# A change to a kernel

A Trainium2 kernel in raw Bass. Each change is traced through the code before it is run; then its result is given, and at the end why.

## The inputs

From the reference program:

~~~python
D_MODEL = 1024
BATCH = 1
SEQ = 512
DEPTH = 2
EPS = 1e-6
N_EVEN = (DEPTH + 1) // 2
N_ODD = DEPTH // 2
A_WIDTH = D_MODEL // 2
A_GROUPS = 8
CONV_A_WIDTH = 31
B_WIDTH = D_MODEL // 2
B_HEADS = 4
B_HEAD_DIM = B_WIDTH // B_HEADS
CHUNK = 128
EVEN_IN = 2 * A_WIDTH + 2 * B_WIDTH
EVEN_MIX = A_WIDTH + B_WIDTH
C_WIDTH = D_MODEL
CONV_C_WIDTH = 3
ODD_IN = 3 * C_WIDTH
PEER_HEADS = 8
N_KEYS = 128
N_EXPERTS = N_KEYS * N_KEYS
D_KEY = 256
D_KEY_HALF = D_KEY // 2
PEER_TOPK = 16
PEER_CHUNK = 128
kernel_name = "hybrid_conv_gmlp_shortconv_peer_adaln"
_drawn_inputs = setup_inputs
def setup_inputs(seed: int = 0) -> dict:
    key = jax.random.key(seed)
    ks = jax.random.split(key, 32)
    f32 = jnp.float32
    nrm = lambda k, shape, s: jax.random.normal(k, shape, f32) * s
    D = D_MODEL
    return {
        "x": nrm(ks[0], (BATCH, SEQ, D), 1.0),
        "c": nrm(ks[1], (BATCH, D), 1.0),
        "mod_w": nrm(ks[2], (DEPTH, D, 6 * D), 0.5 * D ** -0.5),
        "mod_b": nrm(ks[3], (DEPTH, 6 * D), 0.02),
        "norm1_g": 1.0 + nrm(ks[4], (DEPTH, D), 0.02),
        "norm2_g": 1.0 + nrm(ks[5], (DEPTH, D), 0.02),
        "ev_w_in": nrm(ks[6], (N_EVEN, D, EVEN_IN), D ** -0.5),
        "ev_conv_w": nrm(ks[7], (N_EVEN, CONV_A_WIDTH, A_WIDTH), CONV_A_WIDTH ** -0.5),
        "ev_conv_b": nrm(ks[8], (N_EVEN, A_WIDTH), 0.02),
        "ev_cln_g": 1.0 + nrm(ks[9], (N_EVEN, A_WIDTH), 0.02),
        "ev_cln_b": nrm(ks[10], (N_EVEN, A_WIDTH), 0.02),
        "ev_gln_g": 1.0 + nrm(ks[11], (N_EVEN, B_WIDTH), 0.02),
        "ev_gln_b": nrm(ks[12], (N_EVEN, B_WIDTH), 0.02),
        "ev_ws": nrm(ks[13], (N_EVEN, B_HEADS, CHUNK, CHUNK), CHUNK ** -0.5),
        "ev_bs": nrm(ks[14], (N_EVEN, B_HEADS, CHUNK), 0.02),
        "ev_w_out": nrm(ks[15], (N_EVEN, EVEN_MIX, D), EVEN_MIX ** -0.5),
        "od_w_in": nrm(ks[16], (N_ODD, D, ODD_IN), D ** -0.5),
        "od_conv_w": nrm(ks[17], (N_ODD, CONV_C_WIDTH, C_WIDTH), CONV_C_WIDTH ** -0.5),
        "od_w_out": nrm(ks[18], (N_ODD, C_WIDTH, D), C_WIDTH ** -0.5),
        "pk_wq": nrm(ks[19], (DEPTH, D, PEER_HEADS * D_KEY), D ** -0.5),
        "pk_subkeys": nrm(ks[20], (DEPTH, 2, N_KEYS, D_KEY_HALF), D_KEY_HALF ** -0.5),
        "pk_u": nrm(ks[21], (DEPTH, N_EXPERTS, D), D ** -0.5),
        "pk_v": nrm(ks[22], (DEPTH, N_EXPERTS, D), 1.0),
        "final_g": 1.0 + nrm(ks[23], (D,), 0.02),
    }
def setup_inputs(seed=0):
    import zlib
    import numpy as np
    out = dict(_drawn_inputs(seed))
    spreads = {}
    factors = {'ev_cln_g': 3.003,
     'ev_cln_b': 3.17,
     'ev_gln_g': 3.475,
     'ev_gln_b': 3.734,
     'ev_bs': 3.338,
     'final_g': 2.901}
    for name, (base, spread) in spreads.items():
        noise = np.random.default_rng([zlib.crc32(name.encode()), seed]).standard_normal(out[name].shape)
        drawn = base * np.exp(spread * noise) if base else spread * noise
        out[name] = __import__('jax').numpy.asarray(drawn.astype(out[name].dtype))
    for name, factor in factors.items():
        out[name] = (out[name] * factor).astype(out[name].dtype)
    return out
~~~

## The kernel

This version passes the check below. Parts that the changes do not touch are left out, as marked.

~~~python
from contextlib import ExitStack
import numpy as np
import concourse.bass as bass
from concourse import mybir
F32 = mybir.dt.float32
F32R = mybir.dt.float32r
BF16 = mybir.dt.bfloat16
U32 = mybir.dt.uint32
I32 = mybir.dt.int32
ALU = mybir.AluOpType
ACT = mybir.ActivationFunctionType
AX_X = mybir.AxisListType.X
P = 128
D = 1024
KC = D // P
T = 512
EPS = 1e-6
AC = 512 // P
TAPS = 31
# ... lines 20 to 22 left out
TB = T // P
# ... lines 24 to 34 left out
EV_IN, EV_OUT, OD_IN, OD_OUT = 16, KC, 3 * KC, KC
Q_TILES, EXPERT_TILES = 2 * HEADS, NK
BASE = {}
EVAC = {}
_g = _b = 0
for _name, _n, _banked in [("ev_in", EV_IN, 1), ("ev_out", EV_OUT, 1), ("q0", Q_TILES, 1), ("u0", EXPERT_TILES, 1),
                           ("v0", EXPERT_TILES, 0), ("od_in", OD_IN, 1), ("od_out", OD_OUT, 1), ("q1", Q_TILES, 1),
                           ("u1", EXPERT_TILES, 1), ("v1", EXPERT_TILES, 0)]:
    BASE[_name], EVAC[_name] = _g, _b
    _g += _n
    _b += _n * _banked
# ... lines 46 to 51 stand in the diff
HALF = 64
DT = T - P
DB = TB - 1
SLOTS = HEADS * TOPK
GROUPS = DT // GROUP
U_RING = 6
V_RING = 8
# ... lines 59 to 62 left out
GROUP_TILE = TB * TILES_PER_BLOCK + RING
# ... lines 64 to 71 left out
TURN_AFTER = {16 * (b + 1) - 2: b for b in range(1, TB)}
# ... lines 73 to 77 left out
NFIRST, NCAND = OFFS[4], OFFS[-1]
# ... lines 79 to 87 left out
def build(nc, stream, u_rows, mod_rows, x_in, c_in, cols_in, sk_in, ws_in, bs_in, out, act_dram, gate_dram, x_dram):
    with ExitStack() as ctx:
# ... lines 90 to 93 left out
        ps = [ctx.enter_context(nc.psum_tensor(f"bank{i}", [P, 512], F32)) for i in range(6)]
        rows = ctx.enter_context(nc.psum_tensor("rows", [P, D], F32))
        ps += [rows[:, 0:512], rows[:, 512:D]]
        x = sb("x", [P, KC, T])
        h_hi = sb("h_hi", [P, KC, T], F32R)
        h_lo = sb("h_lo", [P, KC, T], F32R)
# ... lines 100 to 109 left out
        stat = act_words[:].rearrange("p (a b) -> p a b", a=4)
        mix_words = sb("mix_words", [P, 2 * AC * P])
        ws = mix_words[:, 0:AC * P].rearrange("p (a b) -> p a b", a=AC)
        bs = mix_words[:, AC * P:].rearrange("p (a b) -> p a b", a=AC)
# ... lines 114 to 152 left out
        ones = sb("ones", [P, P])
# ... lines 154 to 158 left out
        var_c = sb("var_c", [P, 2 * TB])
        root_c = sb("root_c", [P, 2 * TB])
        root_t = sb("root_t", [P, 2 * TB])
# ... lines 162 to 171 left out
        PAD = TAPS - 1
        z = part(0, 4, T)
        a_pad = part(2048, AC, T + PAD + 2)
        conv = part(4224, AC, T)
        v_c = part(6272, AC, T)
        u_c = part(8320, AC, T)
        v_tok = part(10368, AC, T)
# ... lines 179 to 185 stand in the diff
        y_slot = part(12416, 2, T)
        q = part(0, Q_TILES, T)
        work2 = part(2048, 2 * HEADS, NK)
        work2_0 = u_more[:].rearrange("p a (b c) -> p (a b) c", c=NK)
        pick = [part(4096, HEADS, NFIRST, HALF_K), part(4096 + HEADS * HALF_K * NFIRST, HEADS // 2, NCAND, HALF_K)]
        pick_oh = part(0, HEADS // 2 * NCAND * HALF_K // 2).bitcast(BF16)
        scores = part(8192, TB, 2 * HEADS, NK)
# ... lines 193 to 199 left out
        v_out = part(12288, TB, D)
# ... lines 201 to 212 left out
        names = ("inputs late_inputs c_in consts ws_ready mod_a_done mod_g_prod mod_b_done c_rows "
                 "c_ready mod_ready hi_ready lo_ready tile_done bank_done evac hh_ready hl_ready x_ready "
                 "sq_ready ssum diag_ready inv_ready t_ready glu_done act_chain dve_chain pool_chain tap "
# ... lines 216 to 219 left out
        S = {n: sem(n) for n in names}
        def col(name, i):
            return cols[:, COLS[name] + i:COLS[name] + i + 1]
# ... lines 223 to 225 left out
        def glu_in(c, which):
            return (z, z_more)[c // 2][:, 2 * (c % 2) + which, :]
# ... lines 228 to 245 left out
        def _(sp):
# ... lines 247 to 263 left out
            sp.dma_start(ws, ws_in).then_inc(S["late_inputs"], 16)
            sp.dma_start(bs, bs_in).then_inc(S["late_inputs"], 16)
# ... lines 266 to 336 left out
        def _(pool):
            nc.gpsimd.memset(ones[:], 1.0)
# ... lines 339 to 343 left out
            def make_lo(grp, s):
                pool.wait_ge(S["hi_ready"], grp * RING + s + 1)
                nc.gpsimd.tensor_tensor(lo_of(grp, s), w_raw[:, s, :], hi_of(grp, s).bitcast(F32), ALU.subtract
# ... lines 347 to 351 left out
            nc.gpsimd.affine_select(out=ws, in_=ws, compare_op=ALU.is_ge, fill=0.0, base=0,
                                    pattern=[[0, AC], [1, P]], channel_multiplier=-1).then_inc(S["ws_ready"], 1)
            nc.gpsimd.tensor_copy(ident_r[:], ident[:]).then_inc(S["ident_ready"], 1)
            mixer_out = BASE["ev_out"] // RING
            for g in range(RING, EV_IN):
                make_lo(g // RING, g % RING)
                m = g - MOD_G_LAG
                if 0 <= m < MOD_G:
                    tile = mod_b_ring[m % MOD_B_RING]
                    pool.wait_ge(mod_b_ld[m % MOD_B_RING], 16 * (m // MOD_B_RING + 1))
# ... lines 362 to 371 stand in the diff
                    for s in range(RING):
                        make_lo(i, s)
            def lo_behind_residual(l):
                grp, n = BASE[f"q{l}"] // RING, RESIDUAL[l]
                pool.wait_ge(S["x_ready"], XR[n] - 1)
                make_lo(grp, 0)
                pool.wait_ge(S["diag_ready"], ROOTS_BEFORE[n] + 1)
                make_lo(grp, 1)
                pool.wait_ge(S["hl_ready"], HR[n] + KC)
                make_lo(grp, 2)
                make_lo(grp, 3)
            def lo_pair(name):
                for s in range(RING):
                    if name == "od_out" and s == 2:
                        pool.wait_ge(S["z_free"], KC)
                    make_lo(BASE[name] // RING, s)
# ... lines 388 to 407 left out
            for l in range(2):
# ... lines 409 to 439 left out
                pool.wait_ge(S["lo_ready"], BASE[f"v{l}"] + EXPERT_TILES)
        @block.scalar
        def _(act):
            chain = [0]
            def link(ins):
                chain[0] += 1
                ins.then_inc(S["act_chain"], 1)
                act.wait_ge(S["act_chain"], chain[0])
            def make_hi(grp, s, first=False, last_user=2):
# ... lines 449 to 452 left out
                nc.scalar.activation(hi_of(grp, s), w_raw[:, s, :], ACT.Copy).then_inc(S["hi_ready"], 1)
            def make_third_hi(name):
                make_hi(BASE[name] // RING, 2, name == "ev_in", last_user=4)
            def evacuate(grp, s, dst, func, bank, **kw):
                act.wait_ge(S["tile_done"], grp * RING + s + 1)
                nc.scalar.activation(dst, ps[bank][:], func, **kw).then_inc(S["evac"], 1)
            def step(g, dst, func, **kw):
                evacuate(g // RING, g % RING, dst, func, g % 2, **kw)
                if g not in PAIRS:
                    make_hi(g // RING, g % RING + 2)
            def square(k):
                nc.scalar.activation(sq[:, k, :], x[:, k, :], ACT.Square).then_inc(S["sq_ready"], 1)
            def norm_act(n, shift):
# ... lines 466 to 474 left out
                for k in range(KC):
                    act.wait_ge(S["t_ready"], n * KC + k + 1)
                    nc.scalar.activation(h_hi[:, k, :], sq[:, k, :], ACT.Identity, bias=shift(k)
                                         ).then_inc(S["hh_ready"], 1)
            def ln_squares(m, src):
                for c in range(AC):
                    act.wait_ge(S["centred"], m * AC + c + 1)
                    nc.scalar.activation(ln_sq[m][:, c, :], src[:, c, :], ACT.Square).then_inc(S["ln_sqd"], 1)
            def residual_act(name, l):
                base, had = BASE[name], XR[{"ev_out": 0, "od_out": 2}[name]]
                for k in range(KC):
                    step(base + k, y_slot[:, k % 2, :], ACT.Identity, scale=modc(l, 2, k))
                    if k:
                        act.wait_ge(S["x_ready"], had + k)
                        square(k - 1)
                act.wait_ge(S["x_ready"], had + KC)
                square(KC - 1)
            def peer_act(l):
# ... lines 493 to 495 left out
                for grp in range(TB * 4):
                    act.wait_ge(S["sc_mm"], l * TB * 4 + grp + 1)
# ... lines 498 to 502 left out
                def prod_hi(grp, s, head=False):
# ... lines 504 to 507 left out
                    nc.scalar.activation(product(h_hi, s), prod[:, s % 2, :].rearrange("p (m t) -> p m t", t=P),
                                         ACT.Copy).then_inc(S["ph_ready"], 1)
                def first_prod_hi():
                    prod_hi(0, 0, True)
                    act.wait_ge(S["dot"], (l + 1) * SLOTS)
                    nc.scalar.activation(dots[:], dots[:], ACT.Gelu).then_inc(S["dot_act"], 1)
                def u_high(j):
# ... lines 515 to 517 left out
                    nc.scalar.activation(u_hi(j), w_raw[:, j % RING, :], ACT.Copy).then_inc(S["hi_ready"], 1)
                def expert_step(j):
# ... lines 520 to 525 left out
                    nc.scalar.activation(act_ring[:, s, :], ps[s % 2][:, 0:DT], ACT.Gelu).then_inc(S["evac"], 1)
                    act.wait_ge(S["evac"], EVAC[f"u{l}"] + j + 1)
# ... lines 528 to 533 left out
                for j in range(GROUP_TILE):
                    if j in EXP_AHEAD:
                        act.wait_ge(S["exp_in"], l * TB + EXP_AHEAD[j] + 1)
# ... lines 537 to 581 left out
                for m, n in ((0, 0), (2, 0), (0, 1), (2, 1)):
                    if (m, n) == (DB - 1, 1):
                        act.wait_ge(S["tile_done"], BASE[f"v{l}"] + EXPERT_TILES)
                    else:
                        act.wait_ge(S["bank_done"], l * (2 * DB - 1) + n * DB + m + 1)
                    nc.scalar.copy(v_out[:, 1 + m, n * 512:(n + 1) * 512], ps[out_bank(m, n)][:]
# ... lines 588 to 593 left out
            nc.scalar.activation(c_row[:], c_row[:], ACT.Silu).then_inc(S["c_ready"], 1)
            act.wait_ge(S["c_ready"], 1)
            nc.scalar.copy(rows[:], c_row[:]).then_inc(S["c_rows"], 1)
            act.wait_ge(S["inputs"], 16 * N_INPUTS)
            nc.scalar.activation(c_col[:], cols[:, COLS["c"]:COLS["c"] + KC], ACT.Silu).then_inc(S["c_col_ready"], 1)
            for k in range(KC):
                square(k)
# ... lines 601 to 607 stand in the diff
                elif g < 3 * AC:
                    step(g, v_c[:, g - 2 * AC, :], ACT.Gelu)
                else:
                    step(g, u_c[:, g - 3 * AC, :], ACT.Gelu)
                if g == 2 * AC:
                    for n, tap in enumerate(PE_TAPS):
                        nc.scalar.activation(tap_diag[:, n, :], ident[:], ACT.Identity,
                                             scale=col("conv_w", (AC - 1) * TAPS + tap)).then_inc(S["tap_diag"], 1)
                m = g - MOD_G_LAG
                if 0 <= m < MOD_G:
                    act.wait_ge(S["mod_g_prod"], m + 1)
# ... lines 619 to 644 stand in the diff
            norm_act(1, lambda k: modc(0, 3, k))
            peer_act(0)
            norm_act(2, lambda k: modc(1, 0, k))
            nc.scalar.copy(rows[:], c_row[:]).then_inc(S["c_rows"], 1)
            for c in range(KC):
                g = BASE["od_in"] + 3 * c
                if c >= 1:
                    act.wait_ge(S["z_free"], c)
                for w in range(3):
                    evacuate((g + w) // RING, (g + w) % RING, zc[:, w, :], ACT.Copy, (g + w) % 2)
                    if g + w not in PAIRS:
                        make_hi((g + w) // RING, (g + w) % RING + 2)
            make_third_hi("od_out")
            for c in range(KC):
                act.wait_ge(S["z_free"], c + 1)
                nc.scalar.activation(h_hi[:, c, :], y_c[:, c, :], ACT.Copy).then_inc(S["hh_ready"], 1)
# ... lines 661 to 665 left out
        def _(dve):
            chain = [0]
            def link(ins, plus=0):
                chain[0] += 1
                ins.then_inc(S["dve_chain"], 1)
                dve.wait_ge(S["dve_chain"], plus + chain[0])
            V = nc.vector
            def take_diagonal(m, bank, width):
                for b in range(TB):
                    ins = V.scalar_tensor_tensor(out=stat[:, 2 + m, b * P:(b + 1) * P],
                                                 in0=ps[bank][:, b * P:(b + 1) * P], scalar=1.0 / width, in1=ident[:],
                                                 op0=ALU.mult, op1=ALU.mult,
# ... lines 678 to 685 stand in the diff
                for _ in range(3):
# ... lines 687 to 693 stand in the diff
                    ins.then_inc(S["diag_ready"], 1)
# ... lines 695 to 701 stand in the diff
                    dve.wait_ge(S["inv_ready"], ROOTS_BEFORE[n] + 1)
                for k in range(KC + 2):
                    if k < KC and n:
                        V.scalar_tensor_tensor(out=sq[:, k, :], in0=x[:, k, :], scalar=gain_col(k),
                                               in1=ps[5][:], op0=ALU.mult, op1=ALU.mult
                                               ).then_inc(S["t_ready"] if shift else S["out_ready"], 1)
                    if k >= 2 and shift:
                        c = k - 2
                        dve.wait_ge(S["hh_ready"], HR[n] + c + 1)
                        V.scalar_tensor_tensor(out=h_lo[:, c, :], in0=sq[:, c, :], scalar=shift(c),
                                               in1=h_hi[:, c, :].bitcast(F32), op0=ALU.add, op1=ALU.subtract
# ... lines 713 to 722 stand in the diff
                    V.scalar_tensor_tensor(out=src[:, c, :], in0=src[:, c, :], scalar=col(gain_name, c),
                                           in1=ps[ln_bank[m]][:], op0=ALU.mult, op1=ALU.mult
                                           ).then_inc(S["scaled"], 1)
            def mod_row_sum(w, c, dst):
                return V.scalar_tensor_tensor(out=w, in0=w, scalar=1.0, in1=c, op0=ALU.mult, op1=ALU.mult,
# ... lines 728 to 732 left out
            def residual_dve(name, n):
                for k in range(KC):
                    if name == "ev_out":
# ... lines 736 to 738 left out
                    dve.wait_ge(S["evac"], EVAC[name] + k + 1)
                    V.tensor_tensor(x[:, k, :], x[:, k, :], y_slot[:, k % 2, :], ALU.add).then_inc(S["x_ready"], 1)
                    if 2 <= k < KC - 1:
                        add_square(n, k - 1)
                if name == "ev_out":
                    mod_b(MOD_G + 2 * KC - 1)
            def add_square(n, k):
                had = RESIDUAL.index(n) * (KC - 3)
                dve.wait_ge(S["sq_ready"], n * KC + k + 1)
                if k > 1:
                    dve.wait_ge(S["sq_sum"], had + k - 1)
                V.tensor_tensor(sq[:, 0, :], sq[:, 0, :], sq[:, k, :], ALU.add).then_inc(S["sq_sum"], 1)
            def peer_dve(l):
                def dot(n):
                    r = n % U_RING
                    dve.wait_ge(u_ld[r], 16 * (l * len(range(r, SLOTS, U_RING)) + n // U_RING + 1))
                    V.scalar_tensor_tensor(out=u_row(n), in0=u_row(n), scalar=1.0, in1=rows[:], op0=ALU.mult,
                                           op1=ALU.mult, accum_out=dots[:, n:n + 1]).then_inc(S["dot"], 1)
# ... lines 757 to 768 left out
                def retrieve(b, fetched):
# ... lines 770 to 775 left out
                    dve.wait_ge(S["sc_ev"], (l * TB + b + 1) * 4)
# ... lines 777 to 794 left out
                    sums = cand_both.rearrange("p v (h n) -> p (v h) n", n=NCAND)
# ... lines 796 to 819 left out
                    V.tensor_tensor(best_v[:], best_v[:], gate_z.unsqueeze(2).to_broadcast([P, HEADS, TOPK]),
                                    ALU.subtract).then_inc(S["exp_in"], 1)
                    stop_for_dots(b, 2)
                    if b == 0:
                        dve.wait_ge(S["sc_ev"], (l + 1) * TB * 4)
                    def picked(heads, ranks, n, done):
# ... lines 826 to 831 left out
                        dve.wait_ge(S["topk"], b * PICK_STEPS + (l * TB * PICK_STEPS + done + 1))
                        V.tensor_tensor(t, at_rank, code[:, heads, 0:n].unsqueeze(3).to_broadcast([P, nh, n, nr]),
                                        ALU.mult).then_inc(S["topk"], 1)
                        dve.wait_ge(S["topk"], b * PICK_STEPS + (l * TB * PICK_STEPS + done + 2))
                        V.tensor_reduce(best_e[:, heads, ranks], t.rearrange("p h n r -> p h r n"), AX_X, ALU.add
                                        ).then_inc(S["topk"], 1)
                        dve.wait_ge(S["topk"], b * PICK_STEPS + (l * TB * PICK_STEPS + done + 3))
# ... lines 839 to 849 left out
                    dve.wait_ge(S["exp_out"], b + (l * TB + 1))
# ... lines 851 to 862 left out
                    V.tensor_tensor(gate[:], gate[:], gate_z.unsqueeze(2).to_broadcast([P, HEADS, TOPK]),
                                    ALU.mult).then_inc(S["tr_read"], 1)
# ... lines 865 to 880 left out
                def one_hots(g):
# ... lines 882 to 890 left out
                    V.tensor_tensor(oh_j[:, s, :, :, :, :], oh_c.unsqueeze(1).to_broadcast([P, 3, PAIR, NK, 2]),
                                    of_group(gate_p, g), ALU.mult).then_inc(S["oh_ready"], 1)
# ... lines 893 to 917 left out
                def prod_lo(grp, s):
                    grp, s = grp + s // RING, s % RING
                    dve.wait_ge(S["ph_ready"], grp * RING + (l * EXPERT_TILES + s + 1))
                    V.tensor_tensor(product(h_lo, s), prod[:, s % 2, :].rearrange("p (m t) -> p m t", t=P),
                                    product(h_hi, s).bitcast(F32), ALU.subtract).then_inc(S["pl_ready"], 1)
# ... lines 923 to 934 left out
                V.tensor_tensor(dots[:], dots[:], gate_0[:], ALU.mult).then_inc(S["weight"], 1)
                w_low(0, 1)
                prod_lo(0, 1)
                dve.wait_ge(S["weight"], l + 1)
# ... lines 939 to 945 left out
                def axpy(n, at=0):
                    s, had = n % V_RING, (l * SLOTS + n) // V_RING
                    dve.wait_ge(v_ld[s], at * (16 // V_RING) + (had + 1) * 16)
                    if not isinstance(at, int):
                        weight = dots[:, bass.ds(at + n, 1)]
                    else:
                        weight = dots[:, n:n + 1]
                        if n == 0:
                            V.tensor_scalar(rows[:], v_row_ring[:, s, :], weight, None, ALU.mult).then_inc(S["axpy"], 1)
                            return
                    dve.wait_ge(S["axpy"], at + (l * SLOTS + n))
                    V.scalar_tensor_tensor(out=rows[:], in0=v_row_ring[:, s, :], scalar=weight, in1=rows[:],
                                           op0=ALU.mult, op1=ALU.add).then_inc(S["axpy"], 1)
# ... lines 959 to 984 left out
            def norm_gain(n):
# ... lines 986 to 988 left out
                return V.scalar_tensor_tensor(out=gain[:, n, :], in0=mod[:, at:at + KC], scalar=1.0,
                                              in1=cols[:, name:name + KC], op0=ALU.add, op1=ALU.mult)
# ... lines 991 to 995 left out
            V.tensor_copy(iota_2[:], iota_i[:].unsqueeze(2).to_broadcast([P, P, 2]))
            V.tensor_copy(iota_r[:], iota_i[:, 0:NCAND].unsqueeze(2).to_broadcast([P, NCAND, HALF_K]))
# ... lines 998 to 1004 left out
            link(norm_gain(0))
# ... lines 1006 to 1008 left out
            for k in range(KC):
                V.scalar_tensor_tensor(out=sq[:, k, :], in0=x[:, k, :], scalar=gain[:, 0, k:k + 1], in1=ps[5][:],
                                       op0=ALU.mult, op1=ALU.mult).then_inc(S["t_ready"], 1)
# ... lines 1012 to 1015 left out
            add_bias(PE_MODS.stop, KC - PE_MODS.stop, mod[:, PE_MODS.stop:KC])
            dve.wait_ge(S["shift_mm"], N_PE_MODS)
            add_bias(PE_MODS.start, N_PE_MODS, ps[4][:, 0:N_PE_MODS])
            dve.sem_inc(S["mod_ready"], 1)
# ... lines 1020 to 1043 stand in the diff
                    dve.wait_ge(S["tap_mm"], 1)
# ... lines 1045 to 1079 stand in the diff
            add_bias(MOD_A + MOD_G, MOD_B - MOD_G, mod[:, MOD_A + MOD_G:MOD_A + MOD_B])
            norm_gain(1).then_inc(S["mod_ready"], 1)
            dve.wait_ge(S["mod_ready"], 3)
            norm_dve(1, lambda k: gain[:, 1, k:k + 1], lambda k: modc(0, 3, k))
# ... lines 1084 to 1091 left out
            dve.wait_ge(S["hl_ready"], HR[2] + KC)
            link(V.memset(m_pad[:, :, 0:2], 0.0))
            dve.wait_ge(S["c_rows"], 3)
            for c in range(KC):
# ... lines 1096 to 1098 left out
                dve.wait_ge(S["evac"], EVAC["od_in"] + 3 * c + 3)
                link(V.tensor_tensor(m_pad[:, m, 2:2 + T], zc[:, 0, :], zc[:, 1, :], ALU.mult))
                link(V.tensor_scalar(y_c[:, c, :], m_pad[:, m, 0:T], col("od_conv_w", 3 * c), None, ALU.mult))
                for k in (1, 2):
                    link(V.scalar_tensor_tensor(out=y_c[:, c, :], in0=m_pad[:, m, k:k + T],
                                                scalar=col("od_conv_w", 3 * c + k), in1=y_c[:, c, :],
                                                op0=ALU.mult, op1=ALU.add))
                V.tensor_tensor(y_c[:, c, :], y_c[:, c, :], zc[:, 2, :], ALU.mult).then_inc(S["z_free"], 1)
            dve.wait_ge(S["z_free"], KC)
            for c in range(KC):
                dve.wait_ge(S["hh_ready"], 3 * KC + KC + c + 1)
                V.tensor_tensor(h_lo[:, c, :], y_c[:, c, :], h_hi[:, c, :].bitcast(F32), ALU.subtract
                                ).then_inc(S["hl_ready"], 1)
# ... lines 1112 to 1118 left out
            norm_dve(4, lambda k: col("final_g", k), None)
        @block.tensor
        def _(pe):
            MM = nc.tensor.matmul
# ... lines 1123 to 1125 left out
            def project(grp, s, banked=None):
                operands_ready(grp, s)
                pe.wait_ge(S["evac"], banked - 1)
                o = ps[s % 2][:]
                for k in range(KC):
                    hi = w_hi[:, s % 2, k * P:(k + 1) * P]
                    lo = w_lo[:, s % 2, k * P:(k + 1) * P]
                    MM(o, hi, h_hi[:, k, :], start=(k == 0), stop=False)
# ... lines 1134 to 1155 stand in the diff
                first_projections(g, b, operand)
                for s in range(2, RING):
                    project(g, s, b + s)
# ... lines 1159 to 1167 stand in the diff
                MM(ps[5][:], ones[:], sq[:, 0, :], start=True, stop=False)
                pe.wait_ge(S["sq_ready"], n * KC + KC - 1)
                MM(ps[5][:], ones[:], sq[:, KC - 2, :], start=False, stop=False)
                pe.wait_ge(S["sq_ready"], (n + 1) * KC)
                MM(ps[5][:], ones[:], sq[:, KC - 1, :], start=False, stop=True).then_inc(S["ssum"], 1)
                spread_roots(ROOTS_BEFORE[n], 5)
            def square_sum(n, k):
                pe.wait_ge(S["sq_ready"], n * KC + k + 1)
                ins = MM(ps[5][:], ones[:], sq[:, k, :], start=(k == 0), stop=(k == KC - 1))
                if k == KC - 1:
                    ins.then_inc(S["ssum"], 1)
                    spread_roots(ROOTS_BEFORE[n], 5)
            def spread_roots(done, bank, m=0):
                pe.wait_ge(S["diag_ready"], done + 1)
                for b in range(TB):
                    ins = MM(ps[bank][:, b * P:(b + 1) * P], ones[:], stat[:, m, b * P:(b + 1) * P],
                             start=True, stop=True)
                ins.then_inc(S["inv_ready"], 1)
# ... lines 1186 to 1196 stand in the diff
                for grp in range(TB * 4):
                    b = grp // 4
                    if grp >= 2:
                        pe.wait_ge(S["sc_ev"], l * TB * 4 + grp - 1)
                    for w in range(4):
                        hp = 4 * (grp % 4) + w
                        ins = MM(ps[2 + grp % 2][:, w * NK:(w + 1) * NK], q[:, hp, b * P:(b + 1) * P],
# ... lines 1204 to 1207 left out
                for k in range(KC):
                    o = ps[6 + k // 4][:, (k % 4) * P:(k % 4 + 1) * P]
                    MM(o, h_hi[:, k, 0:P], ident_r[:], start=True, stop=False)
                    ins = MM(o, h_lo[:, k, 0:P], ident_r[:], start=False, stop=True)
                ins.then_inc(S["ht_ready"], 1)
                first, banked = BASE[f"u{l}"], EVAC[f"u{l}"]
                def experts(j):
                    pe.wait_ge(S["hi_ready"], first + j + 1)
                    pe.wait_ge(S["lo_ready"], first + j + 1)
                    pe.wait_ge(S["evac"], banked + j - 1)
                    o = ps[j % 2][:, 0:DT]
                    for k in range(KC):
                        hi = u_hi(j)[:, k * P:(k + 1) * P]
                        lo = u_lo(j)[:, k * P:(k + 1) * P]
                        MM(o, hi, h_hi[:, k, P:T], start=(k == 0), stop=False)
                        MM(o, lo, h_hi[:, k, P:T], start=False, stop=False)
                        ins = MM(o, hi, h_lo[:, k, P:T], start=False, stop=(k == KC - 1))
# ... lines 1225 to 1250 left out
                def accumulate(grp, s, start, stop):
# ... lines 1252 to 1254 left out
                    order = [(m, n) for m in range(DB) for n in range(2)]
                    if stop:
                        order = [(m, n) for n in range(2) for m in range(DB)]
                    for m, n in order:
                        p_hi = product(h_hi, s)[:, m, :]
                        p_lo = product(h_lo, s)[:, m, :]
                        hi = w_hi[:, s % 2, n * 512:(n + 1) * 512]
                        lo = w_lo[:, s % 2, n * 512:(n + 1) * 512]
                        o = ps[out_bank(m, n)][:]
                        if start and out_bank(m, n) < 2:
                            pe.wait_ge(S["evac"], banked + EXPERT_TILES - 1 + out_bank(m, n))
                        MM(o, p_hi, hi, start=start, stop=False)
                        MM(o, p_lo, hi, start=False, stop=False)
                        ins = MM(o, p_hi, lo, start=False, stop=stop)
                        if stop and (m, n) != order[-1]:
# ... lines 1270 to 1279 left out
                for k in range(KC):
                    pe.wait_ge(S[f"half{k // 4}"], (l + 1) * TB)
                    if k == KC - 1:
                        pe.wait_ge(S["x_ready"], XR[2 + 2 * l] - KC + 1)
                    for b in range(TB):
# ... lines 1285 to 1291 left out
            for n in range(N_PE_MODS):
                i = KC + PE_MODS.start + n
                pe.wait_ge(mod_a_ld[i % MOD_A_RING], 16 * (i // MOD_A_RING + 1))
                for k in range(KC):
                    ins = MM(ps[4][:, n:n + 1], mod_a_ring[:, i % MOD_A_RING, k * P:(k + 1) * P], c_col[:, k:k + 1],
# ... lines 1297 to 1335 stand in the diff
            projections_and_squares("od_out", 4, 3)
            peer_pe(1)
            sum_squares(4)
N_INPUTS = 2
# ... lines 1340 to 1346 stand in the diff
XR = [0, KC, 2 * KC, 3 * KC, 4 * KC]
HR = [0, 2 * KC, 3 * KC, 5 * KC, 6 * KC]
def kernel(**inputs):
    import concourse.bacc as bacc
    from concourse.bass_utils import run_bass_kernel_spmd
    a = {n: np.asarray(v) for n, v in inputs.items()}
    def tiles(w, order=None):
        t = w.reshape(KC, P, -1, P).transpose(2, 1, 0, 3)
        return t if order is None else t[order]
# ... lines 1356 to 1406 left out
~~~

## The check

Each version is built for the chip and then run in the instruction-level simulator with its race detector on. The run must end, and the outputs must be finite and agree with the reference within bounds. A version can fail by a data race, a semaphore race, a deadlock, NaN or inf, wrong values, a read of memory that it has not written, or a refusal by the build. The simulator fills memory that was never written with NaN and refuses most reads of bytes that still belong to an earlier tile. The race detector takes semaphore waits and drains, with what follows from them, as order. Queue order serves between TensorE's matmuls and transposes, except in the row-tile case below; on another engine it does not order a compute instruction's write after an earlier compute instruction's read, whatever the distance. It also counts as data races, when nothing orders them, two engines on one PSUM bank and 32-partition quadrant, reads included; two matmuls from different row tiles of one tiling mode into one bank and quadrant; and two Pool instructions in which different Q7 cores both read or both write the same 16 partitions, the cores being counted from each operand's start partition. A wait on an engine's compute instruction covers its earlier compute instructions. Most reads of SBUF or PSUM bytes last written under another tensor's name are refused, padding included.

## Change 1, to the kernel above

~~~diff
--- before.py
+++ after.py
@@ -46,6 +46,8 @@
 TILES = _g
 RING = 4
 assert all(b % RING == 0 for b in BASE.values())
+OUT_ORDER = (4, 5, 0, 1, 2, 3, 6, 7)
+OUT_AHEAD = 2
 PAIRS = [BASE[n] for n in ("ev_in", "ev_out", "q0", "od_in", "od_out", "q1")]
 TILES_PER_BLOCK = 16
 GROUP = 8
@@ -179,7 +181,9 @@
         tap_diag = part(10368, len(PE_TAPS), P)
         z_more = part(12416, 4, T)
         ln_sq = [z, part(2048, AC, T)]
-        ln_bank = [4, 5]
+        ln_bank, sq_bank = [4, 5], [2, 3]
+        def v_bank(c):
+            return (2, 4)[c % 2]
         zc = part(0, 4, T)
         m_pad = part(2048, 2, T + 4)
         y_c = part(4096, KC, T)
@@ -362,10 +366,10 @@
                     nc.gpsimd.tensor_tensor(tile, tile, c_row[:], ALU.mult).then_inc(S["mod_g_prod"], 1)
             for s in range(RING):
                 if s == 2:
-                    for c in range(AC):
+                    for c in range(OUT_AHEAD):
                         pool.wait_ge(S["hh_ready"], KC + c + 1)
-                        nc.gpsimd.tensor_tensor(h_lo[:, c, :], conv[:, c, :], h_hi[:, c, :].bitcast(F32), ALU.subtract
-                                                ).then_inc(S["hl_ready"], 1)
+                        nc.gpsimd.tensor_tensor(h_lo[:, AC + c, :], u_c[:, c, :], h_hi[:, AC + c, :].bitcast(F32),
+                                                ALU.subtract).then_inc(S["hl_ready"], 1)
                 make_lo(mixer_out, s)
             def lo_to(at, end):
                 with pool.Fori(at, end) as i:
@@ -601,7 +605,7 @@
             make_hi(0, 0, True)
             make_hi(0, 1, True)
             norm_act(0, lambda k: modc(0, 0, k))
-            for g in range(EV_IN):
+            for g in range(EV_IN - 1):
                 c, which = g // 2, g % 2
                 if c < AC:
                     step(g, glu_in(c, which), (ACT.Copy, ACT.Sigmoid)[which])
@@ -619,26 +623,30 @@
                     tile = mod_b_ring[m % MOD_B_RING]
                     nc.scalar.activation(tile, tile, ACT.Copy, accum_out=mod[:, MOD_A + m:MOD_A + m + 1]
                                          ).then_inc(S["mod_b_done"], 1)
-                if g == EV_IN - 2:
+                if g == 3 * AC:
                     ln_squares(0, v_c)
-            make_third_hi("ev_out")
-            ln_squares(1, conv)
+            def gated_hi(c):
+                act.wait_ge(S["bout"], c + 1)
+                nc.scalar.activation(h_hi[:, AC + c, :], u_c[:, c, :], ACT.Copy).then_inc(S["hh_ready"], 1)
             for c in range(AC):
                 act.wait_ge(S["scaled"], c + 1)
                 nc.scalar.activation(v_c[:, c, :], v_c[:, c, :], ACT.Identity, bias=col("gln_b", c)
                                      ).then_inc(S["ln_out"], 1)
             for c in range(AC):
                 act.wait_ge(S["v_tr"], c + 1)
-                nc.scalar.copy(v_tok[:, c, :], ps[2 + c % 2][:]).then_inc(S["v_tok_ready"], 1)
+                nc.scalar.copy(v_tok[:, c, :], ps[v_bank(c)][:]).then_inc(S["v_tok_ready"], 1)
+            step(EV_IN - 1, u_c[:, AC - 1, :], ACT.Gelu)
+            make_third_hi("ev_out")
+            ln_squares(1, conv)
+            for c in range(OUT_AHEAD):
+                gated_hi(c)
             for c in range(AC):
                 act.wait_ge(S["scaled"], AC + c + 1)
-                ins = nc.scalar.activation(conv[:, c, :], conv[:, c, :], ACT.Silu, bias=col("cln_b", c))
-            link(ins)
-            for c in range(AC):
-                nc.scalar.activation(h_hi[:, c, :], conv[:, c, :], ACT.Copy).then_inc(S["hh_ready"], 1)
-            for c in range(AC):
-                act.wait_ge(S["bout"], c + 1)
-                nc.scalar.activation(h_hi[:, AC + c, :], u_c[:, c, :], ACT.Copy).then_inc(S["hh_ready"], 1)
+                nc.scalar.activation(h_hi[:, c, :], conv[:, c, :], ACT.Silu, bias=col("cln_b", c))
+                nc.scalar.activation(conv[:, c, :], conv[:, c, :], ACT.Silu, bias=col("cln_b", c)
+                                     ).then_inc(S["hh_ready"], 1)
+            for c in range(OUT_AHEAD, AC):
+                gated_hi(c)
             nc.scalar.copy(rows[:], c_row[:]).then_inc(S["c_rows"], 1)
             act.wait_ge(S["mod_ready"], 2)
             residual_act("ev_out", 0)
@@ -678,8 +686,8 @@
                                                  accum_out=var_c[:, m * TB + b:m * TB + b + 1])
                 return ins
             def inverse_roots(norms):
-                n = norms * TB
-                v, r, t = var_c[:, 0:n], root_c[:, 0:n], root_t[:, 0:n]
+                cols_of = slice(norms.start * TB, norms.stop * TB)
+                v, r, t = var_c[:, cols_of], root_c[:, cols_of], root_t[:, cols_of]
                 link(V.tensor_scalar(v, v, EPS, None, ALU.add))
                 link(V.tensor_scalar(r.bitcast(I32), v.bitcast(I32), 1, None, ALU.logical_shift_right))
                 link(V.tensor_scalar(r.bitcast(I32), r.bitcast(I32), -1.0, float(0x5F3759DF), ALU.mult, ALU.add))
@@ -687,7 +695,7 @@
                     link(V.tensor_tensor(t, r, r, ALU.mult))
                     link(V.scalar_tensor_tensor(out=t, in0=t, scalar=-0.5, in1=v, op0=ALU.mult, op1=ALU.mult))
                     link(V.scalar_tensor_tensor(out=r, in0=t, scalar=1.5, in1=r, op0=ALU.add, op1=ALU.mult))
-                for m in range(norms):
+                for m in norms:
                     for b in range(TB):
                         ins = V.tensor_scalar(stat[:, m, b * P:(b + 1) * P], ident[:],
                                               root_c[:, m * TB + b:m * TB + b + 1], None, ALU.mult)
@@ -695,7 +703,7 @@
             def norm_root(n):
                 dve.wait_ge(S["ssum"], n + 1)
                 link(take_diagonal(0, 5, D))
-                inverse_roots(1)
+                inverse_roots(range(1))
             def norm_dve(n, gain_col, shift):
                 if n:
                     norm_root(n)
@@ -713,10 +721,13 @@
                                                ).then_inc(S["hl_ready"], 1)
             def ln_centre(m, src):
                 dve.wait_ge(S["ln_mm"], 2 * m + 1)
-                link(V.tensor_scalar(stat[:, m, :], ps[ln_bank[m]][:], 1.0 / (AC * P), None, ALU.mult))
                 for c in range(AC):
-                    V.tensor_tensor(src[:, c, :], src[:, c, :], stat[:, m, :], ALU.subtract
-                                    ).then_inc(S["centred"], 1)
+                    V.scalar_tensor_tensor(out=src[:, c, :], in0=ps[ln_bank[m]][:], scalar=-1.0 / (AC * P),
+                                           in1=src[:, c, :], op0=ALU.mult, op1=ALU.add).then_inc(S["centred"], 1)
+            def ln_root(m):
+                dve.wait_ge(S["ln_mm"], 2 * m + 2)
+                link(take_diagonal(m, sq_bank[m], AC * P))
+                inverse_roots(range(m, m + 1))
             def ln_scale(m, src, gain_name):
                 dve.wait_ge(S["inv_ready"], ROOTS_BEFORE[1] - 2 + m + 1)
                 for c in range(AC):
@@ -1020,24 +1031,31 @@
             norm_dve(0, None, lambda k: modc(0, 0, k))
             dve.wait_ge(S["hl_ready"], KC)
             link(V.memset(a_pad[:, :, 0:PAD], 0.0))
-            def convolve(c):
-                dve.wait_ge(S["evac"], 2 * c + 2)
-                V.tensor_tensor(a_pad[:, c, PAD:PAD + T], glu_in(c, 0), glu_in(c, 1), ALU.mult
-                                ).then_inc(S["glu_done"], 1)
-                dve.wait_ge(S["glu_done"], c + 1)
+            def taps_of(c):
+                return [tap for tap in range(TAPS) if c < AC - 1 or tap not in PE_TAPS]
+            def conv_taps(c, start, stop):
                 sums = (ps[6][:], ps[7][:])
-                V.tensor_scalar(sums[0], a_pad[:, c, 0:T], col("conv_w", c * TAPS), col("conv_b", c),
-                                ALU.mult, ALU.add).then_inc(S["tap"], 1)
-                V.tensor_scalar(sums[1], a_pad[:, c, 1:1 + T], col("conv_w", c * TAPS + 1), None,
-                                ALU.mult).then_inc(S["tap"], 1)
-                taps = [tap for tap in range(TAPS) if c < AC - 1 or tap not in PE_TAPS]
-                for n, tap in enumerate(taps[2:], 2):
+                for n in range(start, stop):
+                    tap = taps_of(c)[n]
+                    weight = col("conv_w", c * TAPS + tap)
+                    if n == 0:
+                        dve.wait_ge(S["evac"], 2 * c + 2)
+                        V.tensor_tensor(a_pad[:, c, PAD:PAD + T], glu_in(c, 0), glu_in(c, 1), ALU.mult
+                                        ).then_inc(S["glu_done"], 1)
+                        dve.wait_ge(S["glu_done"], c + 1)
+                        V.tensor_scalar(sums[0], a_pad[:, c, 0:T], weight, col("conv_b", c), ALU.mult, ALU.add
+                                        ).then_inc(S["tap"], 1)
+                        continue
+                    if n == 1:
+                        V.tensor_scalar(sums[1], a_pad[:, c, 1:1 + T], weight, None, ALU.mult).then_inc(S["tap"], 1)
+                        continue
                     dve.wait_ge(S["tap"], c * TAPS + n - 1)
                     V.scalar_tensor_tensor(out=sums[tap % 2] if tap < TAPS - 1 else conv[:, c, :],
-                                           in0=a_pad[:, c, tap:tap + T],
-                                           scalar=col("conv_w", c * TAPS + tap), in1=sums[tap % 2],
+                                           in0=a_pad[:, c, tap:tap + T], scalar=weight, in1=sums[tap % 2],
                                            op0=ALU.mult, op1=ALU.add).then_inc(S["tap"], 1)
-                dve.wait_ge(S["tap"], c * TAPS + len(taps))
+                if stop < len(taps_of(c)):
+                    return
+                dve.wait_ge(S["tap"], c * TAPS + stop)
                 ins = V.tensor_tensor(conv[:, c, :], conv[:, c, :], sums[1], ALU.add)
                 if c == AC - 1:
                     link(ins)
@@ -1045,35 +1063,44 @@
                     ins = V.tensor_tensor(conv[:, c, :], conv[:, c, :], ps[3][:], ALU.add)
                 ins.then_inc(S["conv_done"], 1)
                 dve.wait_ge(S["conv_done"], c + 1)
-            for c in range(AC):
-                if c == AC - 1:
-                    ln_centre(0, v_c)
-                convolve(c)
+            def add_mixed(c):
+                dve.wait_ge(S["mixed"], c + 1)
+                V.tensor_tensor(z[:, c % 2, :].rearrange("p (n t) -> p n t", t=P),
+                                ps[v_bank(c)][:].rearrange("p (n t) -> p n t", t=P),
+                                bs[:, c:c + 1, :].to_broadcast([P, T // P, P]), ALU.add).then_inc(S["mixed_read"], 1)
+            def gate_by_mixed(c):
+                dve.wait_ge(S["mixed_read"], c + 1)
+                V.tensor_tensor(u_c[:, c, :], u_c[:, c, :], z[:, c % 2, :], ALU.mult).then_inc(S["bout"], 1)
+            last_block = AC - 1
+            for c in range(last_block):
+                conv_taps(c, 0, TAPS)
+            conv_taps(last_block, 0, 8)
+            ln_centre(0, v_c)
+            conv_taps(last_block, 8, 15)
+            ln_root(0)
+            conv_taps(last_block, 15, 17)
+            ln_scale(0, v_c, "gln_g")
+            conv_taps(last_block, 17, TAPS - len(PE_TAPS))
             ln_centre(1, conv)
-            dve.wait_ge(S["centred"], 2 * AC)
-            for m in range(2):
-                dve.wait_ge(S["ln_mm"], 2 * m + 2)
-                ins = take_diagonal(m, ln_bank[m], AC * P)
-            link(ins)
-            inverse_roots(2)
-            ln_scale(0, v_c, "gln_g")
-            ln_scale(1, conv, "cln_g")
             dve.wait_ge(S["mod_b_done"], MOD_G)
             add_bias(MOD_A, MOD_G, mod[:, MOD_A:MOD_A + MOD_G])
             dve.sem_inc(S["mod_ready"], 1)
             dve.wait_ge(S["ws_ready"], 1)
-            for c in range(AC):
-                dve.wait_ge(S["mixed"], c + 1)
-                V.tensor_tensor(z[:, c % 2, :].rearrange("p (n t) -> p n t", t=P),
-                                ps[6 + c % 2][:].rearrange("p (n t) -> p n t", t=P),
-                                bs[:, c:c + 1, :].to_broadcast([P, T // P, P]), ALU.add).then_inc(S["mixed_read"], 1)
-                dve.wait_ge(S["mixed_read"], c + 1)
-                V.tensor_tensor(u_c[:, c, :], u_c[:, c, :], z[:, c % 2, :], ALU.mult).then_inc(S["bout"], 1)
-            dve.wait_ge(S["hl_ready"], KC + AC)
-            for c in range(AC, KC):
-                dve.wait_ge(S["hh_ready"], KC + c + 1)
-                V.tensor_tensor(h_lo[:, c, :], u_c[:, c - AC, :], h_hi[:, c, :].bitcast(F32), ALU.subtract
-                                ).then_inc(S["hl_ready"], 1)
+            dve.wait_ge(S["evac"], EV_IN)
+            for c in range(OUT_AHEAD):
+                add_mixed(c)
+                gate_by_mixed(c)
+            ln_root(1)
+            ln_scale(1, conv, "cln_g")
+            for c in range(OUT_AHEAD, AC):
+                add_mixed(c)
+                gate_by_mixed(c)
+            dve.wait_ge(S["hl_ready"], KC + OUT_AHEAD)
+            for n in range(OUT_AHEAD, KC):
+                k = OUT_ORDER[n]
+                dve.wait_ge(S["hh_ready"], KC + n + 1)
+                V.tensor_tensor(h_lo[:, k, :], conv[:, k, :] if k < AC else u_c[:, k - AC, :],
+                                h_hi[:, k, :].bitcast(F32), ALU.subtract).then_inc(S["hl_ready"], 1)
             dve.wait_ge(S["c_rows"], 2)
             residual_dve("ev_out", 1)
             dve.wait_ge(S["mod_b_done"], MOD_B)
@@ -1134,22 +1161,23 @@
                     MM(o, lo, h_hi[:, k, :], start=False, stop=False)
                     ins = MM(o, hi, h_lo[:, k, :], start=False, stop=(k == KC - 1))
                 ins.then_inc(S["tile_done"], 1)
-            def first_projections(grp, banked, operand):
+            def first_projections(grp, banked, operand, order=range(KC), steps=range(KC)):
                 for s in range(2):
                     operands_ready(grp, s)
                 if banked:
                     pe.wait_ge(S["evac"], banked)
-                for k in range(KC):
+                for n in steps:
+                    k = order[n]
                     hi = [hi_of(grp, s)[:, k * P:(k + 1) * P] for s in range(2)]
                     lo = [lo_of(grp, s)[:, k * P:(k + 1) * P] for s in range(2)]
-                    pe.wait_ge(S["hh_ready"], operand * KC + k + 1)
+                    pe.wait_ge(S["hh_ready"], operand * KC + n + 1)
                     for s in range(2):
-                        MM(ps[s][:], hi[s], h_hi[:, k, :], start=(k == 0), stop=False)
+                        MM(ps[s][:], hi[s], h_hi[:, k, :], start=(n == 0), stop=False)
                         MM(ps[s][:], lo[s], h_hi[:, k, :], start=False, stop=False)
-                    pe.wait_ge(S["hl_ready"], operand * KC + k + 1)
+                    pe.wait_ge(S["hl_ready"], operand * KC + n + 1)
                     for s in range(2):
-                        ins = MM(ps[s][:], hi[s], h_lo[:, k, :], start=False, stop=(k == KC - 1))
-                        if k == KC - 1:
+                        ins = MM(ps[s][:], hi[s], h_lo[:, k, :], start=False, stop=(n == KC - 1))
+                        if n == KC - 1:
                             ins.then_inc(S["tile_done"], 1)
             def projections(name, n, operand):
                 g, b = BASE[name] // RING, EVAC[name]
@@ -1159,9 +1187,9 @@
                 with pe.Fori(1, n // RING) as i:
                     for s in range(RING):
                         project(i + g, s, i * RING + (b + s))
-            def projections_and_squares(name, operand, n):
+            def projections_and_squares(name, operand, n, order=range(KC), steps=range(KC)):
                 g, b = BASE[name] // RING, EVAC[name]
-                first_projections(g, b, operand)
+                first_projections(g, b, operand, order, steps)
                 for k in range(2, KC):
                     project(g + k // RING, k % RING, b + k)
                 pe.wait_ge(S["sq_sum"], (RESIDUAL.index(n) + 1) * (KC - 3))
@@ -1186,11 +1214,12 @@
             def sum_squares(n):
                 for k in range(KC):
                     square_sum(n, k)
-            def ln_sum(m, src, ready, had):
-                for c in range(AC):
+            def ln_sum(m, bank, src, ready, had, blocks=range(AC)):
+                for c in blocks:
                     pe.wait_ge(ready, had + c + 1)
-                    ins = MM(ps[ln_bank[m]][:], ones[:], src[:, c, :], start=(c == 0), stop=(c == AC - 1))
-                ins.then_inc(S["ln_mm"], 1)
+                    ins = MM(ps[bank][:], ones[:], src[:, c, :], start=(c == 0), stop=(c == AC - 1))
+                if c == AC - 1:
+                    ins.then_inc(S["ln_mm"], 1)
             def peer_pe(l):
                 projections(f"q{l}", Q_TILES, 2 + 3 * l)
                 pe.wait_ge(S["evac"], EVAC[f"u{l}"])
@@ -1297,39 +1326,53 @@
                              start=(k == 0), stop=(k == KC - 1))
                 ins.then_inc(S["shift_mm"], 1)
             first_projections(0, 0, 0)
-            for g in range(2, EV_IN):
+            for g in range(2, 3 * AC + 1):
                 project(g // RING, g % RING, g)
-                if g == 3 * AC:
-                    ln_sum(0, v_c, S["evac"], 2 * AC)
+            ln_sum(0, ln_bank[0], v_c, S["evac"], 2 * AC)
+            project((3 * AC + 1) // RING, (3 * AC + 1) % RING, 3 * AC + 1)
+            ln_sum(0, sq_bank[0], ln_sq[0], S["ln_sqd"], 0)
+            project((3 * AC + 2) // RING, (3 * AC + 2) % RING, 3 * AC + 2)
+            spread_roots(ROOTS_BEFORE[1] - 2, ln_bank[0])
             pe.wait_ge(S["glu_done"], AC)
             pe.wait_ge(S["tap_diag"], len(PE_TAPS))
             for n, tap in enumerate(PE_TAPS):
                 ins = MM(ps[3][:], tap_diag[:, n, :], a_pad[:, AC - 1, tap:tap + T],
                          start=(n == 0), stop=(n == len(PE_TAPS) - 1))
             ins.then_inc(S["tap_mm"], 1)
-            ln_sum(0, ln_sq[0], S["ln_sqd"], 0)
-            ln_sum(1, conv, S["conv_done"], 0)
-            ln_sum(1, ln_sq[1], S["ln_sqd"], AC)
-            for m in range(2):
-                spread_roots(ROOTS_BEFORE[1] - 2 + m, ln_bank[m], m)
-            for c in range(AC):
+            def transpose_v(c):
                 pe.wait_ge(S["ln_out"], c + 1)
+                if c == 1:
+                    pe.wait_ge(S["scaled"], AC)
                 if c >= 2:
                     pe.wait_ge(S["v_tok_ready"], c - 1)
                 for n in range(T // P):
-                    ins = nc.tensor.transpose(ps[2 + c % 2][:, n * P:(n + 1) * P], v_c[:, c, n * P:(n + 1) * P],
+                    ins = nc.tensor.transpose(ps[v_bank(c)][:, n * P:(n + 1) * P], v_c[:, c, n * P:(n + 1) * P],
                                               ident[:])
                 ins.then_inc(S["v_tr"], 1)
+            for c in range(2):
+                transpose_v(c)
+            ln_sum(1, ln_bank[1], conv, S["conv_done"], 0, range(AC - 1))
+            for c in range(2, AC):
+                transpose_v(c)
+            project((EV_IN - 1) // RING, (EV_IN - 1) % RING, EV_IN - 1)
+            ln_sum(1, ln_bank[1], conv, S["conv_done"], 0, range(AC - 1, AC))
             pe.wait_ge(S["ws_ready"], 1)
-            for c in range(AC):
-                pe.wait_ge(S["v_tok_ready"], c + 1)
+            def mix(c):
+                pe.wait_ge(S["v_tok_ready"], min(c + 3, AC))
                 if c >= 2:
                     pe.wait_ge(S["mixed_read"], c - 1)
                 for n in range(T // P):
-                    ins = MM(ps[6 + c % 2][:, n * P:(n + 1) * P], v_tok[:, c, n * P:(n + 1) * P], ws[:, c, :],
+                    ins = MM(ps[v_bank(c)][:, n * P:(n + 1) * P], v_tok[:, c, n * P:(n + 1) * P], ws[:, c, :],
                              start=True, stop=True)
                 ins.then_inc(S["mixed"], 1)
-            projections_and_squares("ev_out", 1, 1)
+            for c in range(2):
+                mix(c)
+            ln_sum(1, sq_bank[1], ln_sq[1], S["ln_sqd"], AC)
+            for c in range(2, AC):
+                mix(c)
+            first_projections(BASE["ev_out"] // RING, EVAC["ev_out"], 1, OUT_ORDER, range(OUT_AHEAD))
+            spread_roots(ROOTS_BEFORE[1] - 1, ln_bank[1], 1)
+            projections_and_squares("ev_out", 1, 1, OUT_ORDER, range(OUT_AHEAD, KC))
             peer_pe(0)
             sum_squares(2)
             projections("od_in", OD_IN, 3)
@@ -1340,7 +1383,7 @@
 N_LATE_INPUTS = 3
 PE_MODS = slice(2, 5)
 N_PE_MODS = PE_MODS.stop - PE_MODS.start
-PE_TAPS = range(24, 30)
+PE_TAPS = range(26, 30)
 MOD_A_ORDER = list(range(KC, 2 * KC)) + list(range(KC))
 ROOTS_BEFORE = (0, 3, 4, 5, 6)
 RESIDUAL = (1, 3)
~~~

### Trace

1. The hunks, in order.
- Constants: `OUT_ORDER`, `OUT_AHEAD = 2`.
- Banks: `sq_bank` = 2, 3; `v_bank(c)` = 2, 4, 2, 4.
- Pool: two `h_lo[:, AC+c]` writes from `u_c`, replacing four from `conv`.
- ScalarE: loop cut to 15 tiles, tile 15 later, `ln_squares(0)` at g = 12, gated copies first, two Silus per block in place of Silu, link, Copy.
- VectorE helpers: `inverse_roots` over a range, `ln_centre` from PSUM, `ln_root`.
- VectorE body: convolution in slices, mixing split 2 + 2, `h_lo` in `OUT_ORDER`.
- TensorE: `first_projections` with order and steps, `ln_sum` with bank and blocks, new schedule over banks 2 to 5.
- `PE_TAPS` becomes 26..29.

2. Pool. It waits `hh_ready` 9 and 10, which `gated_hi(0)` and `gated_hi(1)` raise, since norm 0 gave 8. It writes `h_lo` blocks 4 and 5 from `u_c` 0 and 1, raising `hl_ready` to 9 and 10. VectorE then waits for `KC + OUT_AHEAD` = 10 before its own increments for n = 2..7, so the counts of two producers do not mix. Closed.

3. Does cutting the ScalarE loop at 15 strand anyone? Tile 15 is evacuated by `step(EV_IN - 1, ...)`, which also makes the high part of ev_out tile 1. TensorE projects tile 15 after `transpose_v(3)`; that needs `ln_out` 4 and `v_tok_ready` 2, both issued on ScalarE before the step. The body for m = 15 - `MOD_G_LAG` no longer runs. Whether that m is below `MOD_G` rests on left-out constants, so it stays undecided.

4. The bank 4 path. `ln_sum(0, 4)` waits evac 12 and VectorE reads bank 4 in `ln_centre(0)`. `spread_roots` waits `diag_ready` 2, which follows those reads. `ln_scale(0)` reads it, and `transpose_v(1)` waits `scaled` 4 before writing bank 4. Ordered.

5. The bank 2 path. Squares go in after `ln_sqd` 4 and `take_diagonal(0, 2)` reads them. `transpose_v(0)` waits `ln_out` 1, which follows `scaled` 1 and so the diagonal. The ScalarE copies for c = 0 and 2 read bank 2. `mix(0)` waits `v_tok_ready` 3 and `mix(1)` waits 4, the last readers of banks 2 and 4. `mix(2)` and `mix(3)` wait `mixed_read` 1 and 2. Closed by these numbers.

6. Banks 3 and 5. The taps write bank 3 and VectorE adds it before `conv_done` 4. `ln_sum(1, ..., range(3, 4))` waits that 4 before squares reach bank 3. Bank 5 takes the conv sum in two parts, start at c = 0 and stop at c = 3, with nothing else in the bank between. The later spread into bank 5 waits `diag_ready` 3, after `ln_centre(1)` read it.

7. Tap counts. The last block has 31 - 4 = 27 taps. Slice ends are 8, 15, 17, 27. At n = 26 (tap 30) the wait is 3*31 + 25, meaning n = 24, tap 24, has finished; it wrote `sums[0]`, the operand read. The final wait is 93 + 27, all increments made. Fine.

8. Aliased SBUF. `ln_sq[0]` is `z`: ScalarE writes it after `centred` 1, behind VectorE's gated products. `add_mixed(0)` rewrites `z` after `mixed` 1, behind the matmuls that read the squares. `ln_sq[1]` covers `a_pad`, whose tap readers finish before `tap_mm`. `v_tok` covers `tap_diag`, and ScalarE writes it after `v_tr` 1, later than the tap matmuls. All ordered.

9. Could the engines wait in a ring? TensorE: squares 0 need ScalarE's `ln_squares(0)`, which needs `ln_centre(0)`, which needs only `ln_mm` 1 and glu tile 7. The first root spread needs `ln_root(0)`, before VectorE waits for `tap_mm`. Then `evac` 16, `mixed` 1 and 2, `ln_mm` 4 and `mixed` 3 and 4 follow TensorE's own order. `first_projections` steps 0 and 1 wait `hh_ready` 9, 10 and `hl_ready` 9, 10, from the gated copies and Pool. No ring on the printed lines.

10. Values of the new order. Step n uses k = `OUT_ORDER[n]`; `hh_ready` rises as blocks 4, 5, 0, 1, 2, 3, 6, 7, which matches. `start` is set at n = 0 and `stop` at n = 7, once per bank. The high part is now a Silu with an F32R output, and the low part subtracts it from the fp32 Silu in `conv`. The arithmetic holds.

11. The two Silus touch the same source:
`nc.scalar.activation(h_hi[:, c, :], conv[:, c, :], ACT.Silu, ...)`
`nc.scalar.activation(conv[:, c, :], conv[:, c, :], ACT.Silu, ...).then_inc(S["hh_ready"], 1)`
For c = 0 the first reads `conv[:, 0, :]` and the second overwrites those bytes. Is anything between them? The only wait, `scaled` 5, stands before both. The first carries no increment, and no `link`, drain or wait follows it. The same shape recurs for c = 1, 2 and 3.

12. Does ScalarE's queue close it? The Trainium skill's PSUM page calls the ScalarE queue strict FIFO, but that describes issue. The check states that outside TensorE queue order does not order a write after an earlier read. The `hh_ready` increment comes from the second instruction, so it covers the pair only for later waiters. The removed code had `link(ins)` between the in-place Silu and the copies; that wait went with the block. The read and the write are therefore unordered on every schedule.

13. Elsewhere the same hazard is covered: `add_mixed(2)` rewrites `z[:, 0]` after `gate_by_mixed(0)` read it, with the wait on `mixed_read` 2 between, on an instruction later than the read.

14. Weighing: the `conv` write after the unclosed read is certain and data independent. The lost trip at g = 15 could hang only if hidden constants make it live. The forecast is a data race on `conv` between the paired Silu activations.

Verdict before the run: it fails with a data race (chance of passing: 10 in 100).

### Result

The version passed the check. It also gave the right result on a Trainium2 chip.

## Why change 1 passed

A near version failed with a data race:

~~~text
RaceCondition: Single-core race (core 0)
READ(rows) without proper synchronization with prior op WRITE(rows) which is DVE instruction #212, but this READ is only synchronized with DVE instructions through #211.
Prior Instruction I-7523 : DVE TensorScalarPtr wait:S[tap]>=118 out=[dt.float32@rows_set:[[1024, 128], [1, 512]]] in=[dt.float32@shared_set+3706:[[16384, 128], [1, 512]], dt.float32@cols_set+247:[[312, 128], [1, 1]], dt.float32@rows_set:[[1024, 128], [1, 512]]] op0=AluOpType.mult reverse0=False op1=AluOpType.add reverse1=False apply_transpose=False is_tensor_scalar_addr=False is_scalar_tensor_tensor=True is_tensor_tensor_scan=False negate_second_output=False  update:S[tap]++1
[cut]
~~~

From that version to this one:

~~~diff
--- before.py
+++ after.py
@@ -1384,5 +1384,5 @@
 PE_MODS = slice(2, 5)
 N_PE_MODS = PE_MODS.stop - PE_MODS.start
-PE_TAPS = range(27, 30)
+PE_TAPS = range(26, 30)
 MOD_A_ORDER = list(range(KC, 2 * KC)) + list(range(KC))
 ROOTS_BEFORE = (0, 3, 4, 5, 6)
~~~

What the near version breaks is the tap chain on VectorE. Each tap waits with `dve.wait_ge(S["tap"], c * TAPS + n - 1)`, which covers position n - 2, while the partial sum is chosen by tap number, `sums[tap % 2]`. Tap 30's wait therefore covers the last writer of the sum it reads only if an even number of taps goes to TensorE.

With `PE_TAPS = range(26, 30)`, four go. Tap 30 sits at n = 26 and waits for 93 + 25 = 118. That covers tap 24, the last writer of `sums[0]`, in `rows`.

With `range(27, 30)`, three go. Tap 26 at n = 26 writes `sums[0]` and carries the printed wait `S[tap]>=118`; its input offset 3706 is 2048 + 3 * 544 + 26. Tap 30 at n = 27 waits for only 119, through tap 25, but reads tap 26's sum, which needs 120. This fits "through #211" against #212. The deciding rule comes from the code's counts and the message: the wait must cover the last writer.

The paired Silus on `conv` were not reported. Likely this is because the second is in place. No message confirms that.

The trace in hindsight. The facts in step 11 are true; step 14's forecast of a data race was wrong. Steps 12 and 14 took the second Silu, `nc.scalar.activation(conv[:, c, :], conv[:, c, :], ACT.Silu, ...)`, as a bare overwrite, and called the pair unordered "on every schedule". The printed operands show that it also reads the bytes it writes, over the same elements as the first read; the stated rule about a write after a read was applied without weighing that. The run reported no race.

Step 12 places the removed `link(ins)` rightly, but it does not support the race. That wait ordered the old in-place Silus before the `ACT.Copy` reads of `conv`, a read after a write. In the new order both Silus read the original `conv`, so that read after a write is gone, and the removal does not expose it.

Step 8's order holds, but not for its stated reason: `tap_mm` waits for `glu_done` and `tap_diag`, so it covers TensorE's reads of `a_pad` and not VectorE's last ones, in the last block. Those are covered through `conv_done` 4, `ln_mm` 3 and `centred` 5, before ScalarE writes `ln_sq[1]`.

Step 7 is right: 118 covers n = 24, tap 24. It did not say that this rests on an even count of removed taps. Step 14's possible hang at g = 15 did not occur in the passing version.

To carry over. When taps are moved off a chain that alternates two sums by tap number but waits by position, recount which writer the wait after the gap covers. Before calling a same-engine overwrite a race, check whether the overwriting instruction also reads those same elements in place, and what hazard a removed wait really guarded.
